# A change to a kernel

A Trainium2 kernel in raw Bass. Each change is traced through the code before it is run; then its result is given, and at the end why.

## The inputs

From the reference program:

~~~python
D_MODEL = 1024
BATCH = 1
SEQ = 512
DEPTH = 1
CHUNK = 64
Q_BLOCK = 128
HEAD_DIM = 64
H_DIFF = 4
H_FOX = 6
H_CHUNK = 6
N_PREV_CHUNKS = 8
REL_CLIP = 128
D_FF = 2816
CONV_WIDTH = 3
PLE_DIM = 256
EPS = 1e-6
NEG_INF = -1e30
W_DIFF = H_DIFF * HEAD_DIM
W_FOX = H_FOX * HEAD_DIM
W_CHUNK = H_CHUNK * HEAD_DIM
MIX_WIDTH = W_DIFF + W_FOX + W_CHUNK
IN_SIZES = (W_DIFF,) * 5 + (W_FOX,) * 3 + (H_FOX,) + (W_CHUNK,) * 3
IN_COLS = sum(IN_SIZES)
IN_SPLITS = tuple(int(c) for c in np.cumsum(IN_SIZES)[:-1])
ALIBI_SLOPES = tuple(2.0 ** (-8.0 * (h + 1) / H_DIFF) for h in range(H_DIFF))
SSD_EXPAND = 2
D_SSD = SSD_EXPAND * D_MODEL
SSD_HEADDIM = 64
SSD_HEADS = D_SSD // SSD_HEADDIM
SSD_GROUPS = 8
SSD_STATE = 128
SSD_CONV = 4
SSD_CHUNK = 128
D_XBC = D_SSD + 2 * SSD_GROUPS * SSD_STATE
POOL_WINDOWS = (2, 4, 8, 16)
POOL_GROUPS = len(POOL_WINDOWS)
D_POOL = D_MODEL
POOL_GDIM = D_POOL // POOL_GROUPS
N_BRANCHES = 2
N_EXPERTS = 64
TOP_K = 8
N_EXPERT_GROUPS = 8
def setup_inputs(seed=0):
    out = dict(first_inputs(seed))
    for name, value in second_inputs(seed + 1).items():
        if name != "x":
            out[name + "_2"] = value
    return out
def setup_inputs(seed=0):
    import zlib
    import numpy as np
    out = dict(_drawn_inputs(seed))
    spreads = {}
    factors = {'rel_bias': 3.892,
     'ln_ple': 3.96,
     'norm_mix_g_2': 6.093,
     'conv_b_2': 48.312,
     'D_skip_2': 64.0,
     'ssd_norm_g_2': 51.416,
     'pool_scale_2': 20.559,
     'final_norm_g_2': 7.783,
     'conv_b': 3.03,
     'norm_ffn_g_2': 8.0,
     'router_bias_2': 8.0}
    for name, (base, spread) in spreads.items():
        noise = np.random.default_rng([zlib.crc32(name.encode()), seed]).standard_normal(out[name].shape)
        drawn = base * np.exp(spread * noise) if base else spread * noise
        out[name] = __import__('jax').numpy.asarray(drawn.astype(out[name].dtype))
    for name, factor in factors.items():
        out[name] = (out[name] * factor).astype(out[name].dtype)
    return out
~~~

## The kernel

This version passes the check below. Parts that the changes do not touch are left out, as marked.

~~~python
import math
from contextlib import ExitStack
import concourse.bass as bass
from concourse import mybir
P = 128
T = 512
D = 1024
KD = D // P
TT = T // P
HD = 64
N_DIFF, N_FOX, N_CHUNK = 4, 6, 6
HEADS = N_DIFF + N_FOX + N_CHUNK
FF = 2816
FT = FF // P
# ... lines 15 to 27 left out
COLUMN_SIZES = [
    ("ln_mix", KD), ("ln_ffn", KD), ("ln_ple", KD), ("conv_w", 3 * 2 * FT), ("conv_b", 2 * FT),
# ... lines 30 to 48 left out
RING = NSLOT * PANEL
# ... lines 50 to 56 left out
def two_blocks(nc, A, out_T, u_rows, y_rows):
# ... lines 58 to 63 left out
    with ctx:
# ... lines 65 to 67 left out
        def S(name):
            if name not in sems:
                sems[name] = ctx.enter_context(nc.semaphore(name))
            return sems[name]
# ... lines 72 to 86 left out
        banks = [ctx.enter_context(nc.psum_tensor(f"bank{i}", [P, 512], f32)) for i in range(8)]
# ... lines 88 to 123 left out
        SUMS = {name: 3 * n for n, name in enumerate(("n1", "n2", "n3", "n4", "n5", "n6"))}
# ... lines 125 to 134 left out
        ffn = lay(RING, hid=(FT, T), cv=(6, T), sg=(2, T), ada=(2, T))
        split_at = arena_at + 4 * ffn["end"]
# ... lines 137 to 143 left out
        w_high = rounded("w_high", [P, 2, 2 * KD * P], split_at + 4 * KD * T)
# ... lines 145 to 148 left out
        hid_low = rounded("hid_low", [P, FT, T], arena_at + 4 * RING)
        hid_high = [rounded("hid_high0", [P, 8, T], arena_at + 4 * (RING + FT * T)),
                    rounded("hid_high1", [P, FT - 8, T], split_at)]
        down_high = rounded("down_high", [P, 2, 2 * KD * P], hn_at)
# ... lines 153 to 167 left out
        in2_x = [rounded(f"in2_x{k}", [P, T], at) for k, at in enumerate(
# ... lines 169 to 200 left out
        moe["hid"] = inv[:, 1, :].rearrange("p (a f) -> p a f", f=FE)
# ... lines 202 to 232 left out
        PRODUCTS, _ = places([("z", N_QK + 3 * TT + 1), ("wo", KD), ("up", 2 * FT), ("down", 12), ("ple", 2 * KD),
                              ("x", 9), ("pool", KD), ("ssd", 6 * SG), ("gates", 16), ("ssd_out", 4),
                              ("pool_out", KD), ("wo2", KD), ("router", 1)])
        PRODUCTS = {name: first for name, (first, _) in PRODUCTS.items()}
        ACT_MADE = {name: n + 1 for n, name in enumerate(("lam_exp", "fg_ln", "c_act", "expA", "dt_ln", "dtp_done",
                                                          "tok_done", "g2_row", "scores", "sc_done"))}
        PE_MADE = {name: n + 1 for n, name in enumerate(("tok_ready", "g2_spread", "sc_ready", "counted", "runs_counted",
# ... lines 240 to 248 left out
        def rows(W, k0, k1, c0, c1):
            return W[k0 * P:k1 * P, c0:c1].rearrange("(k p) n -> p k n", p=P)
        def add_panel(copies, semaphore, value, chosen=None, after=None):
            i = len(PANELS)
            s = latest.index(min(latest)) if chosen is None else chosen
# ... lines 254 to 260 left out
        def one(W, k0, k1, c0, c1):
            return [(W, k0, k1, c0, c1, c1 - c0, 0)]
# ... lines 263 to 266 left out
        Z_GROUPS = []
        for pn, (c0, c1) in enumerate(Z_PANELS):
            if pn in V_PANELS:
                Z_GROUPS += [("v", pn, tt, V_PANELS[pn][1]) for tt in range(TT)]
                if pn == FORGET_PANEL:
                    Z_GROUPS.append(("fg", pn, V_PANELS[pn][1], N_FOX))
            else:
                Z_GROUPS += [("qk", pn, c, P) for c in range(0, c1 - c0, P)]
            add_panel(one(A["w_in"], 0, KD, c0, c1), S("product"), PRODUCTS["z"] + len(Z_GROUPS))
        QK_GAIN = [0, 0, 0, 0, 1, 1, 1, 1, 2, 2, 2, 3, 3, 3, 4, 4, 4, 5, 5, 5]
        Z_FREED = []
        n_qk = n_v = 0
        for kind, *_ in Z_GROUPS:
            if kind == "qk":
                n_qk += 1
                Z_FREED.append((S("qk_done"), n_qk))
            else:
                n_v += 1
                Z_FREED.append((S("v_done"), n_v))
        wo_panel = len(PANELS)
        for half in range(2):
            add_panel(one(A["w_out"], 0, KD, 512 * half, 512 * half + 512), S("product"), PRODUCTS["wo"] + 4 * half + 4)
        up_panels, ada_panels, down_panels = [], [], []
        mlp_slots = sorted(range(NSLOT), key=lambda s: latest[s])
        ada_slot = mlp_slots.pop()
        def add_ada_panel():
            m = len(ada_panels)
            ada_panels.append(add_panel(one(A["w_ada"], 0, KD, 512 * m, 512 * m + 512), S("ada_sum"), KD * (m + 1), ada_slot))
        for q in range(FT // 2):
            up_panels.append(add_panel([(A["w_up"], 0, KD, 256 * q, 256 * q + 256, 512, 0),
                                        (A["w_up"], 0, KD, FF + 256 * q, FF + 256 * q + 256, 512, 256)],
# ... lines 298 to 304 stand in the diff
                                             S("product"), PRODUCTS["down"] + 2 * len(down_panels) + 2))
                if len(ada_panels) < 2 * N_ADA:
                    add_ada_panel()
        proj_panel = add_panel(one(A["w_ple_proj"], 0, 2, 0, D), S("product"), PRODUCTS["ple"] + 2 * KD)
        gate_panel = len(PANELS)
        for half in range(2):
            add_panel(one(A["w_ple_gate"], 0, KD, 512 * half, 512 * half + 512), S("product"), PRODUCTS["ple"] + 8 * half + 8)
        w_in2 = A["w_in_2"]
        IN2 = []
        def add_half_panel(copies, value):
            n = len(IN2)
            IN2.append(add_panel(copies, S("product"), value, NSLOT + n % 4, [latest[n // 2]] if n < 4 else [IN2[n - 4]]))
        for c0, c1, v in ((6144, 6304, 2), (6304, 6560, 4), (6560, 6816, 6), (6816, 6944, 7), (6944, 7200, 9)):
            add_half_panel(one(w_in2, 0, KD, c0, c1), PRODUCTS["x"] + v)
        pool_panel = len(PANELS)
        add_half_panel(one(A["pool_w"], 0, KD, 0, 256), PRODUCTS["pool"] + KD)
        for g in range(SG):
            add_half_panel(one(w_in2, 0, KD, 2048 + 256 * g, 2048 + 256 * g + 256), PRODUCTS["ssd"] + 6 * g + 2)
            add_half_panel([(w_in2, 0, KD, 4096 + P * g, 4096 + P * g + P, 256, 0),
                            (w_in2, 0, KD, 5120 + P * g, 5120 + P * g + P, 256, P)], PRODUCTS["ssd"] + 6 * g + 4)
            add_half_panel(one(w_in2, 0, KD, 256 * g, 256 * g + 256), PRODUCTS["ssd"] + 6 * g + 6)
        for q in range(8):
            add_half_panel(one(w_in2, 0, KD, 7200 + 256 * q, 7456 + 256 * q), PRODUCTS["gates"] + 2 * q + 2)
        IN2_UNITS = [(0, 160, [(0, SH), (SH, P)]), (1, 256, [(0, P), (P, P)]), (2, 256, [(0, P), (P, P)]), (3, 128, [(0, P)]),
                     (4, 256, [(0, P), (P, P)])] + [(n, 256, [(0, P), (P, P)]) for n in range(6, 6 + 3 * SG + 8)]
        IN2_TILES = [(u, i) for u, unit in enumerate(IN2_UNITS) for i in range(len(unit[2]))]
        IN2_DONE = [PRODUCTS["x"] + v for v in (2, 4, 6, 7, 9)] + [PRODUCTS["ssd"] + 2 * n + 2 for n in range(3 * SG)] + \
                   [PRODUCTS["gates"] + 2 * n + 2 for n in range(8)]
        SSD_UNIT, GATE_UNIT = 5, 5 + 3 * SG
        SSD_TILE, GATE_TILE = 9, 9 + 6 * SG
        last = {s: [i for i in IN2 if SLOT_OF[i] == NSLOT + s][-1] for s in range(4)}
# ... lines 336 to 350 left out
        for i, (copies, _, _) in enumerate(PANELS):
            counted[SLOT_OF[i]] += 16 * len(copies)
            ARRIVED.append(counted[SLOT_OF[i]])
        W_UNITS, _ = places([("z", len(Z_PANELS)), ("wo", 4), ("up", FT), ("down", 12), ("ple", 4), ("in2", len(IN2_UNITS)),
                             ("pool_out", 4), ("wo2", 4)])
        W_UNITS = {name: first for name, (first, _) in W_UNITS.items()}
        W_LOW, _ = places([("z", len(Z_PANELS)), ("wo", 4), ("up", FT), ("down", 12), ("ple", 4), ("in2", len(IN2_TILES)),
                           ("pool_out", 4), ("wo2", 4)])
        W_LOW = {name: first for name, (first, _) in W_LOW.items()}
        def in2_part(u, of):
            n, width, _ = IN2_UNITS[u]
            if of == "whole":
                return slot(IN2[n], width)
            at = SLOT_AT[SLOT_OF[IN2[n]]]
            v = in2_high[:, u % 2, :] if of == "high" else w_low_flat[:, at:at + HALF]
            return v[:, 0:KD * width].rearrange("p (k n) -> p k n", n=width)
        def in2_tile(j, of):
            u, i = IN2_TILES[j]
            c, width = IN2_UNITS[u][2][i]
            return in2_part(u, of)[:, :, c:c + width]
        def up_columns(pair, parts):
            return parts.rearrange("p k (t c) -> p k t c", t=2)[:, :, :, P * (pair % 2):P * (pair % 2) + P]
        def z_weights(pn, of):
            n = Z_PANELS[pn][1] - Z_PANELS[pn][0]
            v = {"whole": arena[:, SLOT_OF[pn] * PANEL:(SLOT_OF[pn] + 1) * PANEL], "high": z_w_high[pn % 2],
                 "low": w_low[:, SLOT_OF[pn], :]}[of]
            return v[:, 0:KD * n].rearrange("p (k n) -> p k n", n=n)
        def up_high(pair):
            return w_high[:, pair % 2, :].rearrange("p (k t c) -> p k t c", t=2, c=P)
        def up_low(pair):
            return up_columns(pair, w_low[:, SLOT_OF[up_panels[pair // 2]], :].rearrange("p (k n) -> p k n", n=512))
        DOWN_UNITS = [(down_panels[3 * half + n], k0, k1, 4 * half + 2 * pair)
                      for half in range(2) for n, (k0, k1) in enumerate(DOWN_K) for pair in range(2)]
# ... lines 384 to 390 stand in the diff
            if of == "high":
                return {"wo": wo_w_high, "ple": ple_w_high}.get(name, late_w_high)[u % 2][:, :, :]
            pn = {"wo": wo_panel, "ple": gate_panel, "pool_out": bp_panel, "wo2": wo2_panel}[name] + u // 2
            panel = slot(pn, 512) if of == "whole" else w_low[:, SLOT_OF[pn], :].rearrange("p (k n) -> p k n", n=512)
            return panel[:, :, 2 * P * (u % 2):2 * P * (u % 2) + 2 * P]
        def pooled_high_tile(k):
            return pooled_high[0][:, k, :] if k < 4 else pooled_high[(k - 2) // 2][:, k % 2, :]
        def hidden_high(k):
            return hid_high[k // 8 > 0][:, k if k < 8 else k - 8, :]
        def panel_here(eng, i):
            eng.wait_ge(S(f"panel_in_slot{SLOT_OF[i]}"), ARRIVED[i])
        def s_freed(i):
            g, j = divmod(i, 6)
            return (S("z_read"), 2 * g + j - 3) if j >= 4 else (S("s_taps"), 3 * (4 * g + j + 1))
        FILL = ((0,), (1, 2), (3,), (4, 5))
        PARTS = (((0, 0, 8), (1, 0, 4)), ((1, 4, 8), (2, 0, 8)), ((3, 0, 8), (4, 0, 4)), ((4, 4, 8), (5, 0, 8)))
        STEPS = HEADS // 2 * TT
        UNITS, MAPS, SCORED = [], [], []
        for v in range(STEPS):
            pair, qt = divmod(v, TT)
            if pair < N_DIFF // 2:
                maps = [(pair, 4 + pair), (2 + pair, 6 + pair)]
            elif pair < (N_DIFF + N_FOX) // 2:
                maps = [(6 + pair, 9 + pair)]
            else:
                maps = [(9 + pair, 12 + pair)]
            n = len(maps)
            for half in range(2):
                UNITS.append((2 * pair + half, qt, len(MAPS), n))
                SCORED += [len(MAPS) - n * half + 2 * j + half + 1 for j in range(n)]
                MAPS += maps
        UNIT_OF = [u for u, (_, _, _, n) in enumerate(UNITS) for _ in range(n)]
        def table(hh, qt):
            if hh < N_DIFF:
                whole = att["tab_diff"][:, hh, :]
            elif hh < N_DIFF + N_FOX:
                whole = const("causal")
            else:
                whole = att["tab_chunk"][:, hh - N_DIFF - N_FOX, :]
            return whole[:, T - P * (qt + 1):T]
        block = ctx.enter_context(nc.Block())
        @block.sync
        def _(sp):
            for i, (copies, _, _) in enumerate(PANELS):
# ... lines 435 to 478 left out
            for tt in range(TT):
                for half, (done, value) in enumerate((("norm_out", KD * NORM_OUT["n6"]), ("half_out", 0))):
# ... lines 481 to 485 left out
        def _(pool_eng):
# ... lines 487 to 495 left out
            for pn in range(len(Z_PANELS)):
                pool_eng.wait_ge(S("w_high"), pn + 1)
                pool_eng.tensor_tensor(z_weights(pn, "low"), z_weights(pn, "whole"), z_weights(pn, "high").bitcast(f32),
# ... lines 499 to 503 left out
            def low_weights(name):
                for u in range(4):
                    pool_eng.wait_ge(S("w_high"), W_UNITS[name] + u + 1)
                    pool_eng.tensor_tensor(square_weights(name, u, "low"), square_weights(name, u, "whole"),
                                           square_weights(name, u, "high").bitcast(f32), ALU.subtract)\
                            .then_inc(S("w_low"), 1)
            low_weights("wo")
            for pair in range(FT):
                w = up_columns(pair, slot(up_panels[pair // 2], 512))
                pool_eng.wait_ge(S("w_high"), W_UNITS["up"] + pair + 1)
                pool_eng.tensor_tensor(up_low(pair), w, up_high(pair).bitcast(f32), ALU.subtract)\
                        .then_inc(S("w_low"), 1)
            for j in range(len(DOWN_UNITS)):
                pool_eng.wait_ge(S("w_high"), W_UNITS["down"] + j + 1)
                pool_eng.tensor_tensor(unit_weights(j, "low"), unit_weights(j, "whole"),
                                       unit_weights(j, "high").bitcast(f32), ALU.subtract).then_inc(S("w_low"), 1)
            pool_eng.wait_ge(S("product"), PRODUCTS["down"] + 12)
# ... lines 521 to 525 left out
            for j, (u, i) in enumerate(IN2_TILES):
                pool_eng.wait_ge(S("w_high"), W_UNITS["in2"] + u + 1)
                pool_eng.tensor_tensor(in2_tile(j, "low"), in2_tile(j, "whole"), in2_tile(j, "high").bitcast(f32),
# ... lines 529 to 602 left out
        def _(pe):
# ... lines 604 to 607 left out
            def split_product(out, w_high, w_low, x_high, x_low, ready=None):
                for k in range(KD):
                    if ready is not None:
                        ready(k)
                    for n, (w, x) in enumerate(((w_high(k), x_high(k)), (w_high(k), x_low(k)), (w_low(k), x_high(k)))):
                        ins = nc.tensor.matmul(out, w, x, start=k == 0 and n == 0, stop=k == KD - 1 and n == 2)
                return ins
            def high_pass(out, w_high, w_low, x_high, ready=None):
                for k in range(KD):
                    if ready is not None:
                        ready(k)
                    nc.tensor.matmul(out, w_high(k), x_high(k), start=k == 0, stop=False)
                    nc.tensor.matmul(out, w_low(k), x_high(k), start=False, stop=False)
            def low_pass(out, w_high, x_low, ready=None):
                for k in range(KD):
                    if ready is not None:
                        ready(k)
                    ins = nc.tensor.matmul(out, w_high(k), x_low(k), start=False, stop=k == KD - 1)
                return ins
            def staged_product(t, tile, x_high, x_low, first):
                if t == 0:
                    for n in range(2):
                        out, w_high, w_low = tile(n)
                        high_pass(out, w_high, w_low, x_high,
                                  (lambda k: pe.wait_ge(S("x_high"), first + k + 1)) if n == 0 else None)
                out, w_high, w_low = tile(t)
                if t < 2:
                    return low_pass(out, w_high, x_low,
                                    (lambda k: pe.wait_ge(S("x_low"), first + k + 1)) if t == 0 else None)
                return split_product(out, w_high, w_low, x_high, x_low)
            def square_tile(name, bank_of):
                def tile(t):
                    high, low = (square_weights(name, t // 2, of)[:, :, P * (t % 2):P * (t % 2) + P] for of in ("high", "low"))
                    return banks[bank_of(t)][:, :], lambda k: high[:, k, :], lambda k: low[:, k, :]
                return tile
            def norm_sums(name, parts):
                for n, k in enumerate(parts):
# ... lines 645 to 674 left out
            for t, (kind, pn, c, width) in enumerate(Z_GROUPS):
# ... lines 676 to 678 left out
                high, low = z_weights(pn, "high"), z_weights(pn, "low")
                bank = banks[t % 6]
                if kind == "v":
                    now = slice(c * P, (c + 1) * P)
                    ins = split_product(bank[:, 0:width], lambda k: z_x_high[:, k, now], lambda k: x_low[:, k, now],
                                        lambda k: high[:, k, 0:width], lambda k: low[:, k, 0:width])
                else:
                    ins = staged_product(t, lambda n: (banks[n % 6][0:width, :],
                                                       lambda k: high[:, k, c + (n - t) * P:c + (n - t) * P + width],
# ... lines 688 to 769 left out
                if 2 <= v < STEPS + 2:
                    transposes(2 * (v - 2))
                    transposes(2 * (v - 2) + 1)
                if v == 12:
                    sub_sums()
                if v in (14, 15):
                    sub_spread(v - 14)
            for t in range(KD):
                pe.wait_ge(S("w_low"), W_LOW["wo"] + t // 2 + 1)
                if t >= 7:
                    pe.wait_ge(S("h_done"), t - 6)
                staged_product(t, square_tile("wo", lambda n: n % 7), lambda k: wo_x_high[:, k, :], lambda k: x_low[:, k, :],
                               KD).then_inc(S("product"), 1)
            norm_sums("n2", ("sum", 6, 7))
            norm_spread("n2")
            def ada_columns(m):
                pe.wait_ge(S("ada_sum"), KD * (m + 1))
                for i in range(4):
                    ins = nc.tensor.matmul(banks[NORM][:, 4 * m + i:4 * m + i + 1],
                                           ffn["ada"][:, m % 2, P * i:P * i + P], ones[:, 0:1], start=True, stop=True)
                ins.then_inc(S("ada_columns"), 1)
            for i in range(2 * FT):
                pair = i // 2
                pe.wait_ge(S("w_low"), W_LOW["up"] + pair + 1)
                if i >= 6:
                    pe.wait_ge(S("taps"), 2 * (i - 5))
                high, low = up_high(pair), up_low(pair)
                staged_product(i, lambda n: (banks[n % 6][:, :], lambda k: high[:, k, n % 2, :], lambda k: low[:, k, n % 2, :]),
                               lambda k: x_high[:, k, :], lambda k: x_low[:, k, :], 2 * KD).then_inc(S("product"), 1)
                if i % 4 == 1 and i > 8:
                    ada_columns(i // 4 - 2)
            ada_columns(FT // 2 - 2)
# ... lines 802 to 829 stand in the diff
            pe.wait_ge(S("mod_done"), 1)
            norm_sums("n3", ("sum", 6, 7))
            norm_spread("n3")
            pe.wait_ge(S("p_in"), 16)
            for t in range(KD):
                panel_here(pe, proj_panel)
                pe.wait_ge(S("w_low"), W_LOW["ple"] + t // 2 + 1)
                if t >= 3:
                    pe.wait_ge(S("h_done"), 2 * KD + t - 2)
                staged_product(t, square_tile("ple", lambda n: 2 * (n % 3)), lambda k: ple_x_high[:, k, :],
                               lambda k: x_low[:, k, :], 3 * KD).then_inc(S("product"), 1)
                v = slot(proj_panel, D)
                product(banks[2 * (t % 3) + 1][:, :], lambda k: v[:, k, P * t:P * t + P],
                        lambda k: ple["pT"][:, k, :], 2).then_inc(S("product"), 1)
            norm_sums("n4", ("sum", 6, 7))
            norm_spread("n4")
            def in2_product(j, out):
                pe.wait_ge(S("w_low"), W_LOW["in2"] + j + 1)
                high, low = in2_tile(j, "high"), in2_tile(j, "low")
                split_product(out, lambda k: high[:, k, :], lambda k: low[:, k, :], lambda k: in2_x[k][:, :],
                              lambda k: x_low[:, k, :]).then_inc(S("product"), 1)
            def in2_first(n):
                high, low = in2_tile(n, "high"), in2_tile(n, "low")
                return banks[n][0:SH if n == 0 else P, :], lambda k: high[:, k, :], lambda k: low[:, k, :]
            for i in range(9):
                if i >= 6:
                    pe.wait_ge(S("x_copied"), i - 5)
                if i < 2:
                    pe.wait_ge(S("w_low"), W_LOW["in2"] + 2)
                    staged_product(i, in2_first, lambda k: in2_x[k][:, :], lambda k: x_low[:, k, :], 4 * KD)\
                        .then_inc(S("product"), 1)
# ... lines 861 to 868 left out
            panel_here(pe, pool_panel)
# ... lines 870 to 882 left out
            def project_part(i, k0, k1):
                if k0 == 0:
                    pe.wait_ge(*s_freed(i - 2))
                    pe.wait_ge(S("w_low"), W_LOW["in2"] + SSD_TILE + i + 1)
                high, low = in2_tile(SSD_TILE + i, "high"), in2_tile(SSD_TILE + i, "low")
                for k in range(k0, k1):
                    for n, (w, x) in enumerate(((high, in2_x[k][:, :]), (high, x_low[:, k, :]), (low, in2_x[k][:, :]))):
                        ins = nc.tensor.matmul(banks[i % 2][:, :], w[:, k, :], x, start=k == 0 and n == 0,
                                               stop=k == KD - 1 and n == 2)
                if k1 == KD:
# ... lines 893 to 906 left out
            for g in range(SG):
                s = g % 2
                pe.wait_ge(S("xbc_done"), 4 * g + 4)
                for c in range(TT):
# ... lines 911 to 930 left out
                    if g + 1 < SG:
                        for i, k0, k1 in PARTS[c]:
                            project_part(6 * (g + 1) + i, k0, k1)
# ... lines 934 to 965 left out
            for half in range(2):
                for kg in range(2):
                    pn = br_panel + 2 * half + kg
                    panel_here(pe, pn)
# ... lines 970 to 974 left out
            for t in range(KD):
# ... lines 976 to 979 left out
                out, w_high, w_low = square_tile("pool_out", lambda n: n)(t)
                split_product(out, w_high, w_low, pooled_high_tile, lambda k: pooled_low[:, k, :]).then_inc(S("product"), 1)
# ... lines 982 to 997 left out
            panel_here(pe, router_panel)
# ... lines 999 to 1052 left out
                nc.tensor.matmul(banks[3][:, 0:TT * E], const("before"), sel, start=True, stop=False)
# ... lines 1054 to 1063 left out
            def plan_in_rows():
                pe.wait_ge(S("plan_made"), 1)
                for j, name in enumerate(("expert", "lane", "free")):
# ... lines 1067 to 1130 left out
            def hidden_transposes(b, p):
                pe.wait_ge(S("moe_hid"), b + 1)
                for f in range(2):
                    ins = nc.tensor.transpose(banks[4][:, f * P:(f + 1) * P],
                                              moe["hid"][:, p, :].rearrange("p (r f) -> p f r", f=2)[:, f, :], ident)
# ... lines 1136 to 1182 left out
        def _(act):
            def root(out, bank):
                return nc.scalar.activation(out, bank[:, :], ACT.Sqrt, bias=EPS_COLUMN)
            z_panel_end = [max(t for t, g in enumerate(Z_GROUPS) if g[1] == pn) + 1 for pn in range(len(Z_PANELS))]
            def z_high_part(pn):
                if pn < len(Z_PANELS):
                    panel_here(act, pn)
                    if pn >= 2:
                        act.wait_ge(S("product"), PRODUCTS["z"] + z_panel_end[pn - 2])
                    nc.scalar.activation(z_weights(pn, "high"), z_weights(pn, "whole"), ACT.Copy)\
                      .then_inc(S("w_high"), 1)
            def squares(name, ready, k0=0, k1=KD):
                for k in range(k0, k1):
# ... lines 1196 to 1199 left out
                if k1 == KD:
# ... lines 1201 to 1216 left out
            def rounded_tiles(name, out):
                for k in range(KD):
                    act.wait_ge(S("norm_out"), KD * NORM_OUT[name] + k + 1)
                    nc.scalar.activation(out[:, k, :], hn[:, k, :], ACT.Copy).then_inc(S("x_high"), 1)
# ... lines 1221 to 1233 left out
            for t, (kind, pn, c, width) in enumerate(Z_GROUPS):
# ... lines 1235 to 1246 left out
                if kind == "v":
                    v0 = V_PANELS[pn][0]
                    nc.scalar.activation(att["V"][:, c, v0:v0 + width], bank[:, 0:width], ACT.Copy)\
# ... lines 1250 to 1269 left out
            def transposed(u):
# ... lines 1271 to 1274 left out
                nc.scalar.activation(pt_slot(u)[:, 0:W], banks[4 + u % 2][:, 0:W], ACT.Copy).then_inc(S("pt_done"), 1)
            def heads_out(pair):
                act.wait_ge(S("o_ready"), TT * pair + TT)
                nc.scalar.activation(hn[:, pair, :], banks[6 + pair % 2][:, :], ACT.Copy).then_inc(S("o_done"), 1)
            def high_weights(name, u, *free):
                if u % 2 == 0:
                    panel_here(act, {"wo": wo_panel, "ple": gate_panel, "pool_out": bp_panel, "wo2": wo2_panel}[name] + u // 2)
                if free:
                    act.wait_ge(*free)
                nc.scalar.activation(square_weights(name, u, "high"), square_weights(name, u, "whole"), ACT.Copy)\
                  .then_inc(S("w_high"), 1)
            def round_heads(pair):
                act.wait_ge(*((S("qk_done"), N_QK + pair + 1) if pair < N_DIFF // 2 else (S("o_done"), pair + 1)))
                nc.scalar.activation(wo_x_high[:, pair, :], hn[:, pair, :], ACT.Copy).then_inc(S("x_high"), 1)
# ... lines 1289 to 1302 left out
                if v == 11:
                    act.wait_ge(S("o_done"), N_DIFF // 2)
                    for i in range(2):
                        nc.scalar.activation(inv[:, i, :], hn[:, i, :], ACT.Square).then_inc(S("qk_sq"), 1)
                if v == 13:
                    act.wait_ge(S("qk_sum"), N_QK + 1)
                    nc.scalar.activation(SUB_INV, banks[SUB_BANK][:, 0:16], ACT.Sqrt, bias=EPS_COLUMN).then_inc(S("qk_root"), 1)
                if v == 16:
                    for pair in range(N_DIFF // 2 + 1):
                        round_heads(pair)
            def high_part(pair):
                panel_here(act, up_panels[pair // 2])
                if pair >= 2:
                    act.wait_ge(S("product"), PRODUCTS["up"] + 2 * (pair - 1))
                nc.scalar.activation(up_high(pair), up_columns(pair, slot(up_panels[pair // 2], 512)), ACT.Copy)\
                  .then_inc(S("w_high"), 1)
            high_weights("wo", 1)
            after_wo = lambda k: (S("h_done"), k + 1)
            high_weights("wo", 2, S("product"), PRODUCTS["wo"] + 2)
            squares("n2", after_wo, 0, 2)
            high_weights("wo", 3, S("product"), PRODUCTS["wo"] + 4)
            squares("n2", after_wo, 2, 5)
            high_part(0)
            squares("n2", after_wo, 5)
            high_part(1)
            rounded_tiles("n2", x_high)
            nc.scalar.activation(C_ACT, col("c", 0, KD), ACT.Silu).then_inc(S("act_made"), 1)
            def gate(p):
                act.wait_ge(S("taps"), 2 * (2 * p) + 2)
                if p >= 2:
# ... lines 1333 to 1338 stand in the diff
                    act.wait_ge(S("product"), PRODUCTS["up"] + i + 1)
                    if p >= 3:
                        act.wait_ge(S("hid_done"), p - 2)
                    ch = FT * part + p
                    nc.scalar.activation(ffn["cv"][:, i % 6, :], banks[i % 6][:, :], ACT.Identity,
                                         scale=col("conv_w", 2 * 2 * FT + ch), bias=col("conv_b", ch))\
                      .then_inc(S("tap2"), 1)
                if p >= 1:
# ... lines 1347 to 1367 stand in the diff
                if j == 9:
                    squares("n3", after_down, 0, 4)
            squares("n3", after_down, 4)
            high_weights("ple", 0)
            high_weights("ple", 1)
            rounded_tiles("n3", ple_x_high)
            for t in range(KD):
                if t in (2, 4):
                    high_weights("ple", t // 2 + 1, S("product"), PRODUCTS["ple"] + 2 * t)
                act.wait_ge(S("product"), PRODUCTS["ple"] + 2 * t + 1)
                if t >= 2:
                    act.wait_ge(S("ple_mul"), t - 1)
                nc.scalar.activation(ple["gt"][:, t % 2, :], banks[2 * (t % 3)][:, :], ACT.Sigmoid)\
                  .then_inc(S("gt_done"), 1)
                if t >= 1:
                    squares("n4", lambda k: (S("h_done"), 2 * KD + k + 1), t - 1, t)
            squares("n4", lambda k: (S("h_done"), 2 * KD + k + 1), KD - 1)
            def in2_high_part(u):
                panel_here(act, IN2[IN2_UNITS[u][0]])
                if u >= 2:
                    act.wait_ge(S("product"), IN2_DONE[u - 2])
                nc.scalar.activation(in2_part(u, "high"), in2_part(u, "whole"), ACT.Copy).then_inc(S("w_high"), 1)
            act.wait_ge(S("product"), PRODUCTS["ple"] + 2 * KD)
            in2_high_part(0)
            in2_high_part(1)
            for k in range(KD):
                act.wait_ge(S("norm_mul"), KD if k == KD - 1 else k + 1)
                nc.scalar.activation(in2_x[k][:, :], hn[:, k, :], ACT.Identity, bias=mod[:, k:k + 1]).then_inc(S("x_high"), 1)
            nc.scalar.activation(EXP_A, col("A_log")[0:SH, :], ACT.Exp).then_inc(S("act_made"), 1)
            act.wait_ge(S("product"), PRODUCTS["x"] + 1)
# ... lines 1398 to 1408 left out
            for i in range(1, 9):
# ... lines 1410 to 1412 left out
                nc.scalar.activation(pool["x"][:, (i - 1) % 2, PAD:PAD + T], banks[i % 6][:, :], ACT.Copy)\
# ... lines 1414 to 1421 left out
            nc.scalar.activation(cum_parts[2 * SH:3 * SH, :], cum_high[0:SH, :].bitcast(f32), ACT.Copy)
            nc.scalar.activation(dtk["tok"], banks[6][:, 0:TT * 96].rearrange("p (c n) -> p c n", n=96),
                                 ACT.Copy).then_inc(S("act_made"), 1)
            for t in range(KD):
                act.wait_ge(S("product"), PRODUCTS["pool"] + t + 1)
                act.wait_ge(S("product"), PRODUCTS["pool"] + 2 * (t // 2) + 2)
                nc.scalar.activation(mix["pooled"][:, t, :], banks[t % 6][:, :], ACT.Copy,
# ... lines 1429 to 1464 left out
            for g in range(SG):
                for c in range(TT):
# ... lines 1467 to 1471 left out
                    nc.scalar.activation(ssd["xtok"][:, n % 2, :], banks[2][:, 0:3 * P], ACT.Copy)\
# ... lines 1473 to 1487 left out
            for g in range(SG):
# ... lines 1489 to 1493 left out
                for t in (2 * g, 2 * g + 1):
                    act.wait_ge(S("product"), PRODUCTS["gates"] + t + 1)
                    nc.scalar.activation(late["gs"][:, t, :], banks[t % 7][:, :], ACT.Copy)\
# ... lines 1497 to 1504 left out
            for k in range(KD):
                nc.scalar.activation(pooled_high_tile(k), mix["pooled"][:, k, :], ACT.Copy)\
# ... lines 1507 to 1516 left out
            for k in range(KD):
                act.wait_ge(S("mixed"), KD + 2 * k + 2)
                nc.scalar.activation(mixed_high[:, k, :], hn[:, k, :], ACT.Copy).then_inc(S("x_high"), 1)
# ... lines 1520 to 1525 left out
            nc.scalar.activation(moe["g2"][:, 0:512], banks[1][:, :], ACT.Copy)
            nc.scalar.activation(moe["g2"][:, 512:D], banks[2][:, :], ACT.Copy).then_inc(S("act_made"), 1)
# ... lines 1528 to 1530 left out
            def row_tiles(tt):
                for half in range(2):
                    act.wait_ge(S("ut_ready"), 2 * tt + half + 1)
                    columns = moe["ut"][:, tt, :].rearrange("p (k r) -> p k r", k=KD)
                    nc.scalar.activation(columns[:, :, HD * half:HD * half + HD],
                                         banks[4 + (2 * tt + half) % 4][:, :].rearrange("p (r k) -> p k r", k=KD),
                                         ACT.Copy).then_inc(S("ut_done"), 1)
# ... lines 1538 to 1541 left out
            nc.scalar.activation(moe["sc"], banks[2][:, 0:TT * E].rearrange("p (t e) -> p t e", e=E), ACT.Copy)\
# ... lines 1543 to 1545 left out
            def shared_gate(tt):
# ... lines 1547 to 1550 left out
                nc.scalar.activation(moe["sup"][:, tt % 2, :], banks[tt % 2][:, FE:2 * FE], ACT.Copy)\
                  .then_inc(S("sh_up"), 1)
            def shared_hidden(tt):
# ... lines 1554 to 1556 left out
                nc.scalar.activation(moe["shT"][:, tt % 2, :], banks[2][:, 0:2 * P], ACT.Copy).then_inc(S("sh_hT"), 1)
            def shared_out(tt):
                if tt >= 2:
                    act.wait_ge(S(f"shared_stored{tt % 2}"), 16)
                for half in range(2):
                    act.wait_ge(S("sh_y"), 2 * tt + half + 1)
                    nc.scalar.activation(moe["sy"][:, tt % 2, 512 * half:512 * half + 512],
                                         banks[4 + (2 * tt + half) % 4][:, :], ACT.Copy).then_inc(S("y_copied"), 1)
# ... lines 1565 to 1579 left out
            def block_rows(b, p):
                for half in range(2):
                    act.wait_ge(S("moe_tr"), b * 2 + (half + 1))
                    nc.scalar.activation(moe["xT"][:, p, 512 * half:512 * half + 512], banks[half][:, :], ACT.Copy)\
# ... lines 1584 to 1600 left out
            def last_half(tt):
                act.wait_ge(S("acc_T"), 2 * TT + 2 * tt + 2)
                for q in range(4):
                    ins = nc.scalar.activation(hn[:, 4 + q, tt * P:(tt + 1) * P], banks[2 * tt + 1][:, q * P:(q + 1) * P],
                                               ACT.Copy, scale=col("final_norm", 4 + q))
# ... lines 1606 to 1617 left out
        def _(dve):
# ... lines 1619 to 1635 left out
            def low_parts(high, first):
                for k in range(KD):
                    dve.wait_ge(S("x_high"), first + k + 1)
                    nc.vector.tensor_tensor(x_low[:, k, :], hn[:, k, :], high[:, k, :].bitcast(f32), ALU.subtract)\
# ... lines 1640 to 1663 left out
            for t, (kind, *_) in enumerate(Z_GROUPS):
# ... lines 1665 to 1756 left out
            apply_norm("n2", lambda k: col("ln_ffn", k), "out")
            low_parts(x_high, 2 * KD)
            def ada_rows(m):
                panel_here(dve, ada_panels[m])
                if m >= 2:
                    dve.wait_ge(S("ada_columns"), m - 1)
                w = slot(ada_panels[m], 512)
                out = ffn["ada"][:, m % 2, :]
                for k in range(KD):
                    if k == 0:
                        ins = nc.vector.tensor_scalar(out, w[:, k, :], C_ACT[:, 0:1], None, ALU.mult)
                    else:
                        ins = nc.vector.scalar_tensor_tensor(out, w[:, k, :], C_ACT[:, k:k + 1], out, ALU.mult,
                                                             ALU.add)
                    ins.then_inc(S("ada_sum"), 1)
                    dve.wait_ge(S("ada_sum"), KD * m + k + 1)
            dve.wait_ge(S("act_made"), ACT_MADE["c_act"])
            for i in range(2 * FT):
                p, part = divmod(i, 2)
                ch = FT * part + p
                cv, u = ffn["cv"][:, i % 6, :], banks[i % 6]
                dve.wait_ge(S("tap2"), i + 1)
                for back in (1, 2):
                    nc.vector.scalar_tensor_tensor(cv[:, back:T], u[:, 0:T - back],
                                                   col("conv_w", (2 - back) * 2 * FT + ch), cv[:, back:T],
                                                   ALU.mult, ALU.add).then_inc(S("taps"), 1)
                    dve.wait_ge(S("taps"), 2 * i + back)
                if part == 1:
                    dve.wait_ge(S("sg_done"), p + 1)
                    nc.vector.tensor_tensor(ffn["hid"][:, p, :], ffn["sg"][:, p % 2, :], cv, ALU.mult)\
# ... lines 1787 to 1794 stand in the diff
                ada_rows(m)
            for half in range(2):
                for t in range(4 * half, 4 * half + 4):
                    if t in (4, 6):
                        for k in {4: (1, 2, 3), 6: (4, 5)}[t]:
                            add_squares("n3", k)
                    dve.wait_ge(S("product"), PRODUCTS["down"] + 6 * half + 5 + t % 4 // 2)
                    nc.vector.tensor_tensor(h[:, t, :], h[:, t, :], banks[t % 7][:, :], ALU.add)\
                      .then_inc(S("h_done"), 1)
                if half == 0:
                    dve.wait_ge(S("ada_columns"), 2 * N_ADA)
                    nc.vector.tensor_tensor(mod[:, :], banks[NORM][:, 0:N_ADA * KD], col("b_ada", 0, N_ADA * KD),
                                            ALU.add).then_inc(S("mod_done"), 1)
            apply_norm("n3", lambda k: col("ln_ple", k), "out")
            low_parts(ple_x_high, 3 * KD)
            for t in range(KD):
                if 2 <= t < 7:
                    add_squares("n4", t - 1)
                dve.wait_ge(S("gt_done"), t + 1)
                dve.wait_ge(S("product"), PRODUCTS["ple"] + 2 * t + 2)
                nc.vector.tensor_tensor(ple["tmp"][:, t % 2, :], ple["gt"][:, t % 2, :], banks[2 * (t % 3) + 1][:, :],
                                        ALU.mult).then_inc(S("ple_mul"), 1)
                dve.wait_ge(S("ple_mul"), t + 1)
                nc.vector.tensor_tensor(h[:, t, :], h[:, t, :], ple["tmp"][:, t % 2, :], ALU.add)\
                  .then_inc(S("h_done"), 1)
            def modulated(name, gain, first):
                dve.wait_ge(S("mod_done"), 1)
                nc.vector.scalar_tensor_tensor(GAIN1, mod[:, first:first + KD], 1.0, gain, ALU.add, ALU.mult)\
                  .then_inc(S("norm_gain"), 1)
                dve.wait_ge(S("norm_gain"), NORMS[name] - NORMS["n4"] + 1)
                apply_norm(name, lambda k: GAIN1[:, k:k + 1], "mul")
            modulated("n4", col("norm_mix", 0, KD), KD)
            for k in range(KD):
                dve.wait_ge(S("x_high"), 4 * KD + k + 1)
                nc.vector.scalar_tensor_tensor(x_low[:, k, :], hn[:, k, :], mod[:, k:k + 1], in2_x[k][:, :].bitcast(f32),
                                               ALU.add, ALU.subtract).then_inc(S("x_low"), 1)
            dve.wait_ge(S("act_made"), ACT_MADE["dt_ln"])
            dve.wait_ge(S("act_made"), ACT_MADE["expA"])
            dt, sums = dtk["dtp"][0:SH, :], pool["acs"][0:SH, :]
            step(nc.vector.scalar_tensor_tensor(dt, pool["raw"][0:SH, :], 0.0, pool["ab"][0:SH, :], ALU.max, ALU.add))
            step(nc.vector.tensor_scalar(pool["a"][0:SH, :], dt, EXP_A, -1.0, ALU.mult, ALU.mult))
            for c in range(TT):
# ... lines 1837 to 1870 left out
            taps = 0
# ... lines 1872 to 1877 left out
            def read_tile(i):
                nonlocal taps
# ... lines 1880 to 1893 left out
                for back in (1, 2, 3):
# ... lines 1895 to 1897 left out
                    taps += 1
                    dve.wait_ge(S("s_taps"), taps)
# ... lines 1900 to 2140 left out
            def block_hidden(b, p):
                dve.wait_ge(S("moe_sg"), b + 1)
                nc.vector.tensor_tensor(moe["hid"][:, p, :], moe["sg"][:, p, :], banks[2 + p][:, FE:2 * FE], ALU.mult)\
# ... lines 2144 to 2276 left out
~~~

## The check

Each version is built for the chip and then run in the instruction-level simulator with its race detector on. The run must end, and the outputs must be finite and agree with the reference within bounds. A version can fail by a data race, a semaphore race, a deadlock, NaN or inf, wrong values, a read of memory that it has not written, or a refusal by the build. The simulator fills memory that was never written with NaN and refuses most reads of bytes that still belong to an earlier tile.

## Change 1, to the kernel above

~~~diff
--- before.py
+++ after.py
@@ -298,7 +298,8 @@
                                        S("product"), PRODUCTS["up"] + 4 * q + 4, mlp_slots[q % 2]))
             if q >= 1:
                 add_ada_panel()
-        DOWN_K = [(0, 8), (8, 16), (16, 22)]
+        DOWN_K = [(8, 16), (0, 8), (16, 22)]
+        DOWN_ORDER = [k for k0, k1 in DOWN_K for k in range(k0, k1)]
         for half in range(2):
             for k0, k1 in DOWN_K:
                 down_panels.append(add_panel(one(A["w_down"], k0, k1, 512 * half, 512 * half + 512),
@@ -384,7 +385,7 @@
         def unit_weights(j, of):
             pn, k0, k1, t = DOWN_UNITS[j]
             if of == "high":
-                return down_high[:, j % 2, :].rearrange("p (k n) -> p k n", n=2 * P)[:, 0:k1 - k0, :]
+                return (w_high if j == 0 else down_high)[:, j % 2, :].rearrange("p (k n) -> p k n", n=2 * P)[:, 0:k1 - k0, :]
             panel = slot(pn, 512) if of == "whole" else w_low[:, SLOT_OF[pn], :].rearrange("p (k n) -> p k n", n=512)
             return panel[:, 0:k1 - k0, P * (t % 4):P * (t % 4) + 2 * P]
         def square_weights(name, u, of):
@@ -802,28 +803,29 @@
             for j, (pn, k0, k1, t0) in enumerate(DOWN_UNITS):
                 pe.wait_ge(S("w_low"), W_LOW["down"] + j + 1)
                 for t in (t0, t0 + 1):
-                    if t == 7 and k0 == 0:
+                    if t == 7 and k0 == DOWN_K[0][0]:
                         pe.wait_ge(S("h_done"), KD + 1)
                     if j == 0:
                         w = [unit_weights(0, of)[:, :, P * t:P * t + P] for of in ("high", "low")]
-                        high_pass(banks[t][:, :], lambda k: w[0][:, k, :], lambda k: w[1][:, k, :], hidden_high,
+                        high_pass(banks[t][:, :], lambda k: w[0][:, k, :], lambda k: w[1][:, k, :],
+                                  lambda k: hidden_high(DOWN_ORDER[k]),
                                   (lambda k: pe.wait_ge(S("hid_high"), k + 1)) if t == 0 else None)
                         continue
                     for k in range(k0, k1):
                         if t == 0:
-                            pe.wait_ge(S("hid_low"), k + 1)
+                            pe.wait_ge(S("hid_low"), DOWN_ORDER.index(k) + 1)
                         w_high_k, w_low_k = (unit_weights(j, of)[:, k - k0, P * (t - t0):P * (t - t0) + P]
                                              for of in ("high", "low"))
                         for n, (w, x) in enumerate(((w_high_k, hidden_high(k)), (w_high_k, hid_low[:, k, :]),
                                                     (w_low_k, hidden_high(k)))):
-                            ins = nc.tensor.matmul(banks[t % 7][:, :], w, x, start=k == 0 and n == 0,
+                            ins = nc.tensor.matmul(banks[t % 7][:, :], w, x, start=k == DOWN_ORDER[0] and n == 0,
                                                    stop=k == FT - 1 and n == 2)
                 if j == 0:
                     for t in (0, 1):
                         for k in range(KD):
                             pe.wait_ge(S("hid_low"), k + 1)
                             ins = nc.tensor.matmul(banks[t][:, :], unit_weights(0, "high")[:, k, P * t:P * t + P],
-                                                   hid_low[:, k, :], start=False, stop=False)
+                                                   hid_low[:, DOWN_ORDER[k], :], start=False, stop=False)
                 ins.then_inc(S("product"), 1)
                 if j in (4, 5):
                     ada_columns(FT // 2 - 1 + j - 4)
@@ -1333,6 +1335,17 @@
                     act.wait_ge(S("hid_done"), p - 1)
                 nc.scalar.activation(ffn["sg"][:, p % 2, :], ffn["cv"][:, 2 * (p % 3), :], ACT.Silu)\
                   .then_inc(S("sg_done"), 1)
+            def unit_high(j):
+                if j % 2 == 0:
+                    panel_here(act, DOWN_UNITS[j][0])
+                act.wait_ge(S("product"), PRODUCTS["up"] + 2 * FT - 2 if j == 0 else PRODUCTS["down"] + j - 1)
+                nc.scalar.activation(unit_weights(j, "high"), unit_weights(j, "whole"), ACT.Copy)\
+                  .then_inc(S("w_high"), 1)
+            def hidden_parts(k0, k1):
+                for k in range(k0, k1):
+                    act.wait_ge(S("hid_done"), FT if k < 8 else k + 1)
+                    act.wait_ge(S("product"), PRODUCTS["down"] + (k >= 16))
+                    nc.scalar.activation(hidden_high(k), ffn["hid"][:, k, :], ACT.Copy).then_inc(S("hid_high"), 1)
             for p in range(FT):
                 for part in range(2):
                     i = 2 * p + part
@@ -1347,21 +1360,14 @@
                     gate(p - 1)
                 if p + 2 < FT:
                     high_part(p + 2)
-            def unit_high(j):
-                if j % 2 == 0:
-                    panel_here(act, DOWN_UNITS[j][0])
-                act.wait_ge(S("product"), PRODUCTS["down"] + max(j - 1, 0))
-                nc.scalar.activation(unit_weights(j, "high"), unit_weights(j, "whole"), ACT.Copy)\
-                  .then_inc(S("w_high"), 1)
-            def hidden_parts(k0, k1):
-                for k in range(k0, k1):
-                    act.wait_ge(S("hid_done"), FT)
-                    nc.scalar.activation(hidden_high(k), ffn["hid"][:, k, :], ACT.Copy).then_inc(S("hid_high"), 1)
-            unit_high(0)
+                if p == FT - 2:
+                    unit_high(0)
+            hidden_parts(8, 10)
             gate(FT - 1)
+            hidden_parts(10, 16)
+            unit_high(1)
             hidden_parts(0, 8)
-            unit_high(1)
-            hidden_parts(8, FT)
+            hidden_parts(16, FT)
             after_down = lambda k: (S("h_done"), KD + k + 1)
             for j in range(2, len(DOWN_UNITS)):
                 unit_high(j)
@@ -1787,8 +1793,8 @@
                       .then_inc(S("hid_done"), 1)
                 if i % 4 == 0 and i >= 4:
                     ada_rows(i // 4 - 1)
-            for k in range(FT):
-                dve.wait_ge(S("hid_high"), k + 1)
+            for n, k in enumerate(DOWN_ORDER):
+                dve.wait_ge(S("hid_high"), n + 1)
                 nc.vector.tensor_tensor(hid_low[:, k, :], ffn["hid"][:, k, :], hidden_high(k).bitcast(f32),
                                         ALU.subtract).then_inc(S("hid_low"), 1)
             for m in (FT // 2 - 1, FT // 2):
~~~

### Trace

1. The hunks, in order.
   - `DOWN_K` becomes [(8,16),(0,8),(16,22)], and `DOWN_ORDER` = 8..15, 0..7, 16..21 is new. This alters the rows of four of the six down panels.
   - `unit_weights(0,"high")` moves from `down_high[:,0]` to `w_high[:,0]`.
   - The PE down loop takes its k, `start`, and its `hid_high` and `hid_low` waits from the new order. Banks 0..6 are used.
   - On ACT, `unit_high(0)` runs inside the loop at p == 20. `hidden_parts(8,10)` now comes before `gate(21)`. Waits change on `product` and `hid_done`.
   - The DVE low parts run in `DOWN_ORDER`.

2. Panels. `DOWN_UNITS` enumerates `DOWN_K`, so panel n, its rows and its release value 2n+2 stay together, and every panel keeps its size (8, 8 and 6 row tiles). Nothing is misindexed here.

3. Does unit 0 in `w_high[:,0]` overwrite weights still in use? The slot last held pair 20, read by products i = 40 and 41. `unit_high(0)` waits for `PRODUCTS["up"] + 2 * FT - 2` = up+42, which is i = 41 complete. Pool's read of pair 20 came before the `w_low` value that PE waited for. `high_part(21)` went to slot 1 at p = 19. The `w_high` count still runs pair 21, unit 0, unit 1. The slot is safe.

4. Can ACT hang at p = 20 on `panel_here(down_panels[0])`? Just before that panel in order stands ada panel 9, whose slot is freed at `ada_sum` 72, the end of `ada_rows(8)` at DVE i = 36. DVE i = 36 needs tap2 37 and `sg_done` up to 18. ACT has issued both (gate(19) is already issued). `ada_rows(8)` needs `ada_columns` 7, given by PE at i = 33. No cycle shows; the slot-choosing and SP lines are partly left out, so this rests on the printed part.

5. Overlaps of `hid_high`. `hid_high1` starts at `split_at` and is 14 × 2048 = 28672 bytes. `w_high` starts at `split_at` + 16384, so tiles 8..15 lie below it and tiles 16..21 lie over it.
   - Tiles 8..15 wait for `PRODUCTS["down"] + 0`, meaning all 44 up products, so the operands of the up products are finished with.
   - Tiles 16..21 wait for down+1, when unit 0 has been read.
   - `hid_high0` follows `hid` in `ffn`, exactly over cv (6) and sg (2). Tiles 0..7 wait for `hid_done` 22, the last reader of cv and sg.

   All three are ordered.

6. `hid_low` occupies the bytes of `ffn["hid"]`. DVE waits `hid_high` n+1 for tile `DOWN_ORDER[n]`. ACT issues tiles 8,9 | 10..15 | 0..7 | 16..21, the same sequence. ACT's read of each hid tile precedes its increment, and DVE writes in place. The counts agree.

7. PE arithmetic. Unit 0 has weight rows 8..15 at local k = 0..7 with x = `hidden_high(8..15)`. For unit 1, `start` is k == 8 and n == 0. Unit 2 at t = 0 waits `DOWN_ORDER.index(0)+1` = 9. The stop k = 21 is last in order. For t = 7 the wait `k0 == DOWN_K[0][0]` falls at the first write of bank 0 in half 1. The sums are right.

8. `down_high` lies at `hn_at`. Unit 1 uses its slot 1 after down+0, unit 2 slot 0 after down+1, unit 3 slot 1 after down+2. Unit 2's slot has no prior down user. This holds.

9. What now protects the PSUM banks when the down product starts? The up products used `banks[i % 6]`: i = 42 has bank 0, i = 43 has bank 1. Each is read by ACT (`cv` activation) and then twice by DVE, in `scalar_tensor_tensor(cv[:, back:T], u[:, 0:T - back], ...)`, giving taps 85, 86 for i = 42 and 87, 88 for i = 43. The down product's t = 0 writes bank 0 with `start` at k = 0.

10. The waits PE passes before that write:
   - the loop at i = 42 waits taps 74, and at i = 43 taps 76;
   - `ada_columns(FT // 2 - 2)` is m = 9 and waits `ada_sum` 80, which `ada_rows(9)` ends at DVE i = 40, before the taps of i = 41, 42 and 43;
   - `w_low` down+1 follows `unit_high(0)`, issued at p = 20;
   - `hid_high` 1.

   In the old code `hid_high` 1 followed `act.wait_ge(S("hid_done"), FT)`, so every tap was finished. That protection is what the hunk changes.

11. What stands behind `hid_high` 1 now? On ACT, p = 21: `cv` for i = 42 and 43 (product 43 and 44, `hid_done` 19), then `gate(20)` with taps 4·20+2 = 82 and `hid_done` 19. Then comes `hidden_parts(8, 10)` with k = 8: `hid_done` 9 and product up+44. The highest tap value behind it is 82. The wait for 86 is in `gate(21)`, issued after tiles 8 and 9. So taps 85 and 86 are not before `hid_high` 1 or 2 by any semaphore.

12. Does timing hide it? DVE's multiply for p = 20 waits `sg_done` 21, from `gate(20)`; only then do the taps of i = 42 run. ACT goes straight from `gate(20)` to the copy of tile 8, roughly 0.6 µs of 512 columns, and then PE may start. DVE must do the p = 20 multiply plus two tap instructions of about 512 elements reading PSUM, each followed by a wait. PE's `start` matmul on bank 0 therefore very likely falls inside those reads. Even otherwise, nothing orders them. The Trainium skill's PSUM page says the hardware does not arbitrate two engines on one bank and quadrant; it raises a collision, and readers mostly get wrong data.

13. Bank 1. Before t = 1 PE needs `hid_high` 8, which lies behind `gate(21)` and taps 86. Taps 87 and 88 of i = 43 are not covered by 86 either, so a second unordered pair exists, though the six copies in between make overlap less likely. Banks 2 and 3 for unit 1 were last used at i = 38 and 39. Unit 1's `w_low` stems from `unit_high(1)`, issued after `gate(21)` with taps 86, so those taps are long past.

14. Weighing. Slots, counts, order and aliasing of SBUF close. The fault is the early `hid_high` signal: it no longer implies that DVE has finished reading bank 0 (and bank 1) of the last up pair. Wrong down sums or hidden tiles could follow, but the unordered PE write against the DVE read is met first. The forecast is a data race on bank 0.

Verdict before the run: it fails with a data race (chance of passing: 6 in 100).

### Result

The version failed with a data race.

~~~text
PsumBankConflict: PSUM bank conflict (core 0): PE WRITE(bank0) and the earlier DVE READ(bank0) both use PSUM bank 0, partitions 0-31, and nothing orders them: the earlier instruction is DVE instruction #630 and engine PE is only synchronized with DVE instructions through #626.
Prior Instruction I-12334 : DVE TensorScalarPtr wait:S[tap2]>=43 out=[dt.float32@arena_set+23553:[[37928, 128], [1, 511]]] in=[dt.float32@bank0_set:[[512, 128], [1, 511]], dt.float32@cols_set+89:[[810, 128], [1, 1]], dt.float32@arena_set+23553:[[37928, 128], [1, 511]]] op0=AluOpType.mult reverse0=False op1=AluOpType.add reverse1=False apply_transpose=False is_tensor_scalar_addr=False is_scalar_tensor_tensor=True is_tensor_tensor_scan=False negate_second_output=False  update:S[taps]++1
Current Instruction I-4165 :  PE Matmult wait:S[hid_high]>=1 out=[dt.float32@bank0_set:[[512, 128], [1, 512]]] in=[dt.float32r@hid_high1_60_set:[[7168, 128], [1, 512]], dt.float32r@w_high_53_set:[[4096, 128], [1, 128]]] start_tensor_calc=True stop_tensor_calc=False tile_size=(128, 128) tile_position=(0, 0) 
~~~

## Trying a fix

Steps 10, 11 and 13 hold: `tap2` >= 43 and 511 columns make DVE #630 the tap giving 85 on bank 0, while PE, at `hid_high` >= 1, knows DVE only through #626. PE must wait for `taps` 86 before bank 0 and 88 before bank 1.

~~~diff
--- before.py
+++ after.py
@@ -807,4 +807,5 @@
                         pe.wait_ge(S("h_done"), KD + 1)
                     if j == 0:
+                        pe.wait_ge(S("taps"), 2 * (2 * FT - 1 + t))
                         w = [unit_weights(0, of)[:, :, P * t:P * t + P] for of in ("high", "low")]
                         high_pass(banks[t][:, :], lambda k: w[0][:, k, :], lambda k: w[1][:, k, :],
~~~

With `FT` = 22 the new waits are 86 at t = 0 and 88 at t = 1, the end of the last reads of banks 0 and 1; the later banks were read earlier still. DVE reaches 88 from products 43 and 44 and `gate(20)`, all issued without any down product, so no cycle arises. `taps` ends at 88 exactly. The main remaining risk is an overlap hidden in left-out lines, since the simulator stopped at the first down matmul. Chance of passing: 88 in 100.

The patched version passed the check.

The run confirms that the two waits supply the missing order and that no deadlock or further fault shows in simulation; the patched version was not run on a chip. The patch cures the fault: 86 and 88 are the last taps on banks 0 and 1, no more. Each high pass of unit 0 is held only behind the taps up to the last one on its own bank; the pass on bank 0 may still run beside taps 87 and 88, which read bank 1. Later units follow in PE's order, so no other place needs mending.

## Why change 1 failed

The rule is the checker's message plus the Trainium skill's PSUM page: TensorE writing while VectorE reads one bank and quadrant raises `PSUM_COLLISION`, and readers mostly get wrong data. Before the change, `act.wait_ge(S("hid_done"), FT)` stood ahead of the first `hid_high` and covered all 88 taps. A chip would be harmed whenever the two overlap (not run).

The trace in hindsight. The forecast was right. Steps 10 and 11 decided it: no wait behind `hid_high` 1 passes taps 82, while bank 0 needs 86. The result confirms the bank 0 pair of step 9, and #626 agrees with step 10's `ada_sum` 80: two taps of i = 41, the p = 20 multiply and then the named tap follow. Step 12's timing was a guess and was not needed, since the message speaks only of missing order. Step 4 leaned partly on left-out slot and SP lines; the run got past that point without a hang. Step 13's second pair, bank 1 against taps 87 and 88, is not named by the message and was not run alone; the patched version orders it by its wait at t = 1.

To carry over. When a signal is moved earlier or its wait is loosened, list everything the old wait also proved, PSUM bank reads by a third engine included, and check that each reuse of a bank is still ordered after its last reader, by a direct wait or through other waits.
